# A change to a kernel

A Trainium2 kernel in raw Bass. Each change is traced through the code before it is run; then its result is given, and at the end why.

## The inputs

From the reference program:

~~~python
D_MODEL = 1024
BATCH = 1
SEQ = 1024
DEPTH = 1
SSM_WIDTH = D_MODEL // 2
SSM_GROUP = 16
SSM_GROUPS = SSM_WIDTH // SSM_GROUP
SSM_STATE = 64
N_HEADS = 8
HEAD_DIM = 64
ATTN_WIDTH = N_HEADS * HEAD_DIM
KV_DIM = HEAD_DIM
IDX_HEADS = 4
IDX_DIM = 64
INDEX_TOPK = 256
Q_BLOCK = 128
N_BRANCH = 2
D_FF = -(-8 * D_MODEL // (3 * 256)) * 256
RMS_EPS = 1e-6
DT_MIN = 1e-3
DT_MAX = 1e-1
IN_SIZES = (SSM_WIDTH, ATTN_WIDTH, KV_DIM, KV_DIM, IDX_HEADS * IDX_DIM, IDX_DIM, IDX_HEADS, N_BRANCH * D_MODEL)
IN_COLS = sum(IN_SIZES)
IN_SPLITS = tuple(int(s) for s in np.cumsum(IN_SIZES)[:-1])
DEPTH_2 = 2
SSD_HEAD_DIM = 64
SSD_WIDTH = D_MODEL
SSD_HEADS = SSD_WIDTH // SSD_HEAD_DIM
SSD_GROUPS = 4
SSD_STATE = 128
SSD_CONV = 4
SSD_CHUNK = 128
SSD_CONV_CH = SSD_WIDTH + 2 * SSD_GROUPS * SSD_STATE
DA_QK_DIM = 64
DA_V_DIM = 128
DA_HEADS = D_MODEL // DA_V_DIM
DA_QK_WIDTH = DA_HEADS * 2 * DA_QK_DIM
DA_WIDTH = DA_HEADS * DA_V_DIM
REL_BUCKETS = 32
REL_MAX_DIST = 128
def setup_inputs(seed=0):
    out = dict(first_inputs(seed))
    for name, value in second_inputs(seed + 1).items():
        if name != "x":
            out[name + "_2"] = value
    return out
def setup_inputs(seed=0):
    import zlib
    import numpy as np
    out = dict(_drawn_inputs(seed))
    spreads = {}
    factors = {'norm1_g': 3.127,
     'A_re': 8.0,
     'B_re': 3.105,
     'B_im': 3.172,
     'C_re': 3.15,
     'C_im': 3.205,
     'b_glu': 8.0,
     'q_norm_g': 8.0,
     'k_norm_g': 8.0,
     'idx_k_norm_g': 6.019}
    for name, (base, spread) in spreads.items():
        noise = np.random.default_rng([zlib.crc32(name.encode()), seed]).standard_normal(out[name].shape)
        drawn = base * np.exp(spread * noise) if base else spread * noise
        out[name] = __import__('jax').numpy.asarray(drawn.astype(out[name].dtype))
    for name, factor in factors.items():
        out[name] = (out[name] * factor).astype(out[name].dtype)
    return out
~~~

## The kernel

This version passes the check below. Parts that the changes do not touch are left out, as marked.

~~~python
from contextlib import ExitStack
import numpy as np
import concourse.bass as bass
from concourse import mybir
from concourse.alu_op_type import AluOpType as ALU
F32 = mybir.dt.float32
F32R = mybir.dt.float32r
U32 = mybir.dt.uint32
ACT = mybir.ActivationFunctionType
AX = mybir.AxisListType
P = 128
L = 1024
D = 1024
TT = L // P
KD = D // P
NC = 512
EPS = 1e-6
DMA = 16
HUGE = 1e30
class Place:
    left = []
    def __init__(self, nc, tag):
        self.nc, self.tag, self.ctx, self.signals, self.numbers = nc, tag, ExitStack(), ExitStack(), []
        self.cleared = []
# ... lines 25 to 28 left out
        for place in self.cleared:
# ... lines 30 to 33 left out
    def close(self):
        self.__exit__(None, None, None)
# ... lines 36 to 46 left out
    def sb(self, name, shape, dt=F32, side="left"):
        return self.ctx.enter_context(self.nc.sbuf_tensor(f"{self.tag}_{name}", shape, dt, side=side))
    def ps(self, name, shape, dt=F32):
        return self.ctx.enter_context(self.nc.psum_tensor(f"{self.tag}_{name}", shape, dt))
    def sem(self, name):
        sem = self.signals.enter_context(self.nc.semaphore(f"{self.tag}_{name}"))
        self.numbers.append(sem.num)
        return sem
# ... lines 55 to 57 left out
    def __init__(self, eng, sem):
        self.eng, self.sem, self.base, self.n = eng, sem, 0, 0
# ... lines 60 to 92 left out
def make_identity(nc, ident):
    with Place(nc, "id") as pl:
        zero = pl.sem("zeroed")
        made = pl.sem("made")
        with nc.Block(no_gpsimd_drain=True) as block:
            @block.gpsimd
            def _(pool):
                pool.memset(ident[:, :], 0.0).then_inc(zero, 1)
                pool.wait_ge(zero, 1)
                pool.affine_select(out=ident[:, :], in_=ident[:, :], compare_op=ALU.not_equal, fill=1.0,
# ... lines 103 to 110 stand in the diff
    def load(self, eng, sem):
        at = 0
        for src in self.loads:
            n = src.shape[1]
            eng.dma_start(self.raw[:, :, at:at + n], src.rearrange("(k p) n -> p k n", p=P)).then_inc(sem, DMA)
            at += n
class FirstItems:
    def __init__(self, nc, tag, AT, W, n=2, room=None, shared=None):
        self.n, self.AT, self.W = n, AT, W
        self.spare_sa, self.spare_sw = [], []
        self.place = pl = Place(nc, tag).__enter__()
        if room is None:
            self.a = pl.sb("a", [P, 2, NC], side="right") if shared is None else shared.a
            self.w = pl.sb("w", [P, 2, D], side="right") if shared is None else shared.w
            self.sa = [pl.sb(f"sa{i}", [P, 2, NC], F32R, side="right") for i in range(n)]
            self.sw = [pl.sb(f"sw{i}", [P, 2, D], F32R, side="right") for i in range(n)]
        else:
            rounded, self.w, self.a = room
            flat = rounded[:, :, :, :].rearrange("p a k l -> p (a k l)")
# ... lines 130 to 133 left out
        self.split = pl.sem("item_split")
# ... lines 135 to 149 left out
    def close(self):
        self.place.close()
class FirstTiles:
    def __init__(self, AT, W, place, raw_a, raw_w, flat):
        self.n, self.AT, self.W = len(raw_a), AT, W
        self.ahead, self.early = [], 0
        self.place, self.flat = place, flat
        self.a, self.w = raw_a, raw_w
        n = self.n
        self.sa = [flat[:, i * D:(i + 1) * D].rearrange("p (a n) -> p a n", a=2) for i in range(n)]
        self.sw = [flat[:, (n + i) * D:(n + i + 1) * D].rearrange("p (a n) -> p a n", a=2) for i in range(n)]
        self.loaded = [place.sem(f"item_loaded{i}") for i in range(n)]
        self.rounded = place.sem("item_rounded")
        self.split = place.sem("item_split")
# ... lines 164 to 192 left out
    def close(self):
        self.place.close()
def tiles_of(flat, n=None):
# ... lines 196 to 210 left out
class SevenProducts:
    EARLY = (0, 1, 4, 5)
    RING = 6
    def __init__(self, pl, begun, following, loads, chunks):
        self.B = {n: pl.sb(f"X_{n}", [P, 2, KH, NC], F32R) for n in ("B22", "T1", "T2")}
# ... lines 216 to 220 left out
        self.raw = pl.sb("raw", [P, KD, 2 * P])
# ... lines 222 to 228 left out
        self.loads, self.order = loads, product_order(chunks)
# ... lines 230 to 244 left out
    def load(self, eng, sem):
        for u, src in enumerate(self.loads):
            eng.dma_start(self.raw[:, :, u * P:(u + 1) * P], src.rearrange("(k p) n -> p k n", p=P)).then_inc(sem, DMA)
    def source(self, raw, name):
        if name in STATIONARY:
            k, n = STATIONARY[name]
            return raw[:, k:k + KH, n:n + P]
        return self.sums[:, SUMS.index(name), :, :]
    def add(self, eng, raw, i):
        a11, a12, a21, a22 = (raw[:, k:k + KH, n:n + P] for n in (0, P) for k in (0, KH))
        s2, s1, s3, s4 = (self.sums[:, q, :, :] for q in range(4))
# ... lines 256 to 267 stand in the diff
        g_ld = pl.sem("gain_loaded")
        pre_ld = pl.sem("first_loaded")
        pre_hi = pl.sem("first_rounded")
        pre_lo = pl.sem("first_split")
        squared = pl.sem("squares_summed")
        mean = pl.sem("mean_ready")
        root = pl.sem("root_ready")
        inv = pl.sem("inverse_ready")
        diag = pl.sem("diagonals_ready")
        turned = pl.sem("features_turned")
        hi = pl.sem("hi_stored")
        lo = pl.sem("lo_stored")
        with nc.Block(no_gpsimd_drain=True) as block:
            @block.sync
            def _(sp):
                for t in range(TT):
                    sp.dma_start(xin[:, t, :], x[t * P:(t + 1) * P, :]).then_inc(ld[t], DMA)
                    if t == 1:
                        sp.dma_start(gc[:, :], g.rearrange("(k p) -> p k", p=P),
                                     allow_slow_non_contiguous=True).then_inc(g_ld, DMA)
# ... lines 288 to 290 left out
            def _(act):
                def root_of(p):
                    act.wait_ge(mean, p + 1)
                    act.activation(st[:, 2, p * HT:(p + 1) * HT], st[:, 1, p * HT:(p + 1) * HT], ACT.Sqrt).then_inc(root, 1)
                def upper(p, k):
                    act.wait_ge(turned, p * KD + k + 1)
                    act.activation(XT[:, 0, k, p * NC:(p + 1) * NC], pT[:, k, :], ACT.Copy,
                                   scale=gc[:, k:k + 1]).then_inc(hi, 1)
                for t in range(TT):
                    act.wait_ge(ld[t], DMA)
                    if t:
                        act.wait_ge(squared, t)
                    act.activation(sq[:, :], xin[:, t, :], ACT.Square, accum_out=st[:, 0, t:t + 1]).then_inc(squared, 1)
                    if t == HT:
                        root_of(0)
                        act.wait_ge(g_ld, DMA)
# ... lines 307 to 357 left out
S_GROUPS, S_CH, S_N = 32, 16, 64
S_J = S_GROUPS // 2
# ... lines 360 to 362 left out
S_E, S_CP = 2 * S_J * S_C, 2 * S_J * (S_T + 1) * S_CH
class StateSpace:
    def __init__(self, pl, late, src):
# ... lines 366 to 381 left out
        self.loads = 2
# ... lines 383 to 386 left out
    def cmul(self, eng, ln, o, a, b, shape, neg=False, at0=0):
# ... lines 388 to 395 left out
        ln(eng.tensor_tensor(v, a[1], b[0], ALU.mult))
        if neg:
# ... lines 398 to 406 stand in the diff
        width = min(NC, seg[0].shape[1])
        for i in range(seg[0].shape[1] // width):
            chunks.append((seg, i * width, width))
    N = len(chunks) * G
    at, PW, cB, CP, Wn, E = ss.at, ss.PW, ss.cB, ss.CP, ss.Wn, ss.E
    shape = (P, S_J, S_CH)
# ... lines 413 to 426 stand in the diff
        pool_chain = pl.sem("pool")
        phase_in = pl.sem("phase_argument_ready")
        phase = pl.sem("phase_ready")
        e_made = pl.sem("decays_made")
# ... lines 431 to 437 stand in the diff
                def load(c):
                    seg, col, width = chunks[c]
                    if c >= 2:
# ... lines 441 to 446 stand in the diff
                    (seg, col, width), g = chunks[i // G], i % G
                    sp.dma_start(seg[1][g * P:(g + 1) * P, col:col + width], stage[:, b, :width]).then_inc(out_st[b], DMA)
                    if i == G - 2:
                        sp.wait_ge(e_made, 1)
                        sp.dma_start(kept["E"], ss.wide[:, 0:S_E]).then_inc(e_st, DMA)
# ... lines 452 to 463 stand in the diff
                def split_weights(c):
# ... lines 465 to 468 left out
                    dve.tensor_copy(ws[c % 2][:, 0, :, :width], raw[:, :, :width]).then_inc(rounded, 1)
                    dve.wait_ge(rounded, c)
                    dve.tensor_tensor(ws[c % 2][:, 1, :, :width], raw[:, :, :width], ws[c % 2][:, 0, :, :width].bitcast(F32),
# ... lines 472 to 489 left out
                dve.wait_ge(ss.loaded, ss.loads * DMA)
# ... lines 491 to 585 left out
            def _(act):
                for i in range(N):
# ... lines 588 to 592 left out
                    act.activation(stage[:, b, :width], acc[:, b, :width], seg[3]).then_inc(moved, 1)
                    if i == 1:
                        act.wait_ge(phase_in, 1)
                        act.activation(at["sn"], at["r"], ACT.Sin).then_inc(phase, 1)
                        act.activation(at["cs"], at["h"], ACT.Sin).then_inc(phase, 1)
# ... lines 598 to 603 stand in the diff
                    ss.cmul(pool, link, (Wn[:, 0, :, s, :], Wn[:, 1, :, s, :]), (cB[:, 0, :, :], cB[:, 1, :, :]),
                            [wide_of(q) for q in pw(S_T - 1 - s)], shape, at0=ss.half)
MADE = ("P5", "P7", "P4", "P6")
REDUCED = ("P1", "P2", "P6", "P5", "P7", "P3", "P4")
INTO = {"P1": (0, 0, 0), "P2": (1, 0, 0), "P6": (0, 0, 1), "P5": (1, 1, 1), "P7": (0, 1, 1), "P3": (1, 0, 1), "P4": (0, 1, 0)}
def reduce_blocks(nc, tag, AT, W, TW, res, out, g, begun, spare, long, short, turns=None, XT=None, pre=None, after=(), sums_stored=(), room=None, banks=None):
    K = W.shape[0]
    KP = K // P // 2
    NP = len(REDUCED)
    N = NP * KP
    NS, R = 4, 8
    final = XT is None
    F0 = begun.n
    items = [(name, k) for name in REDUCED for k in range(KP)]
    place = {item: i for i, item in enumerate(items)}
# ... lines 619 to 629 left out
    loads = [0] * N
    for j in range(F0, N):
        loads[j] = (j >= A0) * (1 + (items[j][0] in ("P1", "P2", "P4"))) + 2 * len(early_at.get(j, [])) + (j in late_at) + (j in part_at)
    with Place(nc, tag) as pl:
        y = pl.sb("y", [P, TT, D])
        sq = pl.sb("sq", [P, D]) if room is None else room
        st = pl.sb("st", [P, 6, TT])
        if final:
            gb = pl.sb("gb", [P, D])
        else:
            dg = pl.sb("dg", [P, TT, P])
            gc = pl.sb("gc", [P, KD])
# ... lines 642 to 656 left out
        g_ld = pl.sem("gain_loaded")
# ... lines 658 to 661 left out
        split = pl.sem("item_split")
# ... lines 663 to 665 left out
        squared = pl.sem("squares_summed")
        joined = pl.sem("half_squares_joined")
        mean = pl.sem("mean_ready")
        root = pl.sem("root_ready")
        inv = pl.sem("inverse_ready")
        out_st = pl.store_sem("out_stored")
# ... lines 672 to 681 left out
        def rows(k, second):
            return slice((second * KP + k) * P, (second * KP + k + 1) * P)
# ... lines 684 to 801 left out
                def root_of(p):
                    act.wait_ge(mean, p + 1)
                    act.activation(st[:, 2, p * HT:(p + 1) * HT], st[:, 1, p * HT:(p + 1) * HT], ACT.Sqrt).then_inc(root, 1)
# ... lines 805 to 868 left out
                def mean_of(p):
                    s = slice(p * HT, (p + 1) * HT)
                    if p:
                        dve.wait_ge(squared, TT + HT)
                        dve.tensor_tensor(st[:, 0, s], st[:, 4, s], st[:, 5, s], ALU.add).then_inc(joined, 1)
                        dve.wait_ge(joined, 1)
                    else:
                        dve.wait_ge(squared, HT)
                    dve.tensor_scalar(st[:, 1, s], st[:, 0, s], 1.0 / D, EPS, ALU.mult, ALU.add).then_inc(mean, 1)
# ... lines 878 to 886 left out
                def scale(t):
                    dve.scalar_tensor_tensor(y[:, t, :], y[:, t, :], st[:, 3, t:t + 1], gb[:, :], ALU.mult,
                                             ALU.mult).then_inc(scaled, 1)
# ... lines 890 to 934 left out
                def store(t):
                    if final:
                        pool.wait_ge(scaled, t + 1)
                    else:
                        pool.wait_ge(added, added_to("P4", t - HT) if t >= HT else added_to("P3", t))
                    pool.dma_start(out[t * P:(t + 1) * P, :], y[:, t, :]).then_inc(out_st, DMA)
# ... lines 941 to 954 left out
    N = 2 * KT
# ... lines 956 to 961 left out
        sq = pl.sb("sq", [P, D])
        st = pl.sb("st", [P, 4, TT])
        acc = pl.ps("acc", [P, HT, 2, NC])
        pT = acc[:, :, :, :].rearrange("p t h n -> p (t h) n")
        ld = [pl.sem(f"item_loaded{s}") for s in range(2)]
        res_ld = pl.store_sem("residual_loaded")
        g_ld = pl.sem("gain_loaded")
# ... lines 969 to 974 left out
        squared = pl.sem("squares_summed")
        mean = pl.sem("mean_ready")
        root = pl.sem("root_ready")
        inv = pl.sem("inverse_ready")
        out_st = [pl.store_sem(f"out_stored{q}") for q in range(2)]
        dg = pl.sb("dg", [P, TT, P])
        gc = pl.sb("gc", [P, KD])
        diag = pl.sem("diagonals_ready")
        turned = pl.sem("features_turned")
        early = pl.sem("first_half_moved")
        early_lo = pl.sem("first_half_split")
        late = pl.sem("second_half_moved")
# ... lines 987 to 1060 left out
                def root_of(p):
                    act.wait_ge(mean, p + 1)
                    act.activation(st[:, 2, p * HT:(p + 1) * HT], st[:, 1, p * HT:(p + 1) * HT], ACT.Sqrt).then_inc(root, 1)
# ... lines 1064 to 1111 left out
                def mean_of(p):
                    s = slice(p * HT, (p + 1) * HT)
                    dve.wait_ge(squared, (p + 1) * HT)
                    dve.tensor_scalar(st[:, 1, s], st[:, 0, s], 1.0 / D, EPS, ALU.mult, ALU.add).then_inc(mean, 1)
# ... lines 1116 to 1167 left out
                def store(t):
                    pool.wait_ge(added, t + 1)
                    pool.dma_start(out[t * P:(t + 1) * P, :], y[:, t, :]).then_inc(out_st[t // HT], DMA)
# ... lines 1171 to 1195 left out
    R = X7.RING
# ... lines 1197 to 1202 left out
        p1, u2, u3, gate0 = (pl.sb(n, [P, NC]) for n in ("p1", "u2", "u3", "gate0"))
# ... lines 1204 to 1218 left out
        split = pl.sem("operand_split")
# ... lines 1220 to 1230 left out
        out_st = [pl.store_sem(f"out_stored{s}") for s in range(2)]
# ... lines 1232 to 1467 left out
def merge_branches(nc, tag, ysT, yaT, Ws, Wa, gT, mT, begun, first_raw, ahead):
    KS = 4
    G = 2 * KD
    with Place(nc, tag) as pl:
        raw = first_raw.rearrange("p (t k) n -> p t k n", t=2)
# ... lines 1473 to 1480 left out
        split = pl.sem("operand_split")
        g_ld = [pl.sem(f"gates_loaded{s}") for s in range(2)]
# ... lines 1483 to 1486 left out
        out_st = [pl.sem(f"out_stored{s}") for s in range(2)]
        src = [(t, x, b, k) for b in range(2) for k in range(KS) for t, x in (((ysT, yaT)[b], y), ((Ws, Wa)[b], w))]
        with nc.Block(no_gpsimd_drain=True) as block:
# ... lines 1490 to 1528 left out
            def _(dve):
                for i, (_, t, b, k) in enumerate(src):
                    dve.wait_ge(rounded, i + 1)
                    dve.tensor_tensor(t[:, b, 1, k], raw[:, i % 2, k], t[:, b, 0, k].bitcast(F32), ALU.subtract).then_inc(split, 1)
                for i in range(G):
                    s = i % 2
                    dve.wait_ge(summed, i + 1)
                    dve.wait_ge(g_ld[s], (i // 2 + 1) * 2 * DMA)
# ... lines 1537 to 1551 left out
            def _(act):
                for i, (_, t, b, k) in enumerate(src):
                    act.wait_ge(raw_ld[i], DMA)
                    act.activation(t[:, b, 0, k], raw[:, i % 2, k], ACT.Copy).then_inc(rounded, 1)
# ... lines 1556 to 1563 left out
A_H, A_D = 8, 64
I_H = 4
TOPK = 256
Q0, K0, V0, QI0, KI0, WI0 = 512, 1024, 1088, 1152, 1408, 1472
GONE = -3e38
# ... lines 1569 to 1598 stand in the diff
        out_st = [pl.sem(f"scan_stored{b}") for b in range(B)]
# ... lines 1600 to 1609 stand in the diff
                    if i % 2 == 0:
                        sp.dma_start(kept["WT"][:, n * NC:(n + 1) * NC], stage[:, b, :]).then_inc(out_st[b], DMA)
# ... lines 1612 to 1651 stand in the diff
                    if i >= B:
                        act.wait_ge(out_st[b], i // B * DMA)
                    if i % 2 == 0:
# ... lines 1655 to 1703 stand in the diff
                    n, b = i // 2, i % B
                    if i >= B:
                        pe.wait_ge(moved, i - B + 1)
                    for q in range(4):
                        if i % 2 == 0:
                            mm = pe.transpose(acc[:, b, q * P:(q + 1) * P],
                                              ss.Wn[:, n // 4, (n % 4) * 4 + q, :, :].rearrange("p s q -> p (s q)"), ident[:, :])
                            continue
                        j, rows = 4 * (n // 2) + q, slice((n % 2) * S_N, (n % 2 + 1) * S_N)
                        for c in range(2):
# ... lines 1714 to 1728 stand in the diff
    width = [(qb + 1) * P for qb in range(TOPK // P, TT)]
    bits = [1 << (SEARCH_BITS - 1 - i) for i in range(SEARCH_BITS)]
# ... lines 1731 to 1734 left out
def masks_and_gates(nc, tag, F, wi, M, XT, Wg, gT, constants):
    FIRST = TOPK // P
    CW, G, B = 2 * P, 4, 4
    chunks = Wg.shape[1] // CW
    blocks = list(range(FIRST, TT))
    NB = len(blocks)
    ON_ACT = (NB - 2, NB - 1)
# ... lines 1742 to 1749 left out
    with Place(nc, tag) as pl:
# ... lines 1751 to 1757 left out
        stage = pl.sb("stage", [P, B, NC])
# ... lines 1759 to 1780 left out
        split = pl.sem("w_split")
        summed = pl.sem("group_summed")
        moved = pl.sem("group_moved")
        out_st = [pl.sem(f"out_stored{b}") for b in range(B)]
# ... lines 1785 to 1972 left out
    N = 2 * TT
# ... lines 1974 to 1976 left out
    place = {}
# ... lines 1978 to 1987 left out
        S = pl.sb("S", [P, 3, L])
# ... lines 1989 to 2022 left out
        turned = pl.sem("exp_transposed")
# ... lines 2024 to 2028 left out
        out_st = [pl.store_sem(f"out_stored{q}") for q in range(2)]
# ... lines 2030 to 2375 left out
                def move(n):
                    q, qb, a = n // 2, n % N // 2, n % 2
                    act.wait_ge(turned, n + 1)
                    if q >= 2:
                        act.wait_ge(summed, q - 1)
                    act.activation(ET[:, q % 2, 0:qb + 1, a, :], pE[:, 0:qb + 1, :], ACT.Copy).then_inc(moved, 1)
# ... lines 2382 to 2454 left out
    G, B = 8, 4
# ... lines 2456 to 2466 left out
    R = 5
# ... lines 2468 to 2471 left out
        stage = pl.sb("stage", [P, B, NC])
# ... lines 2473 to 2500 left out
        p1, u2, u3 = (stage[:, q, :] for q in range(3))
        bank = pl.ps("bank", [P, 8, NC])
# ... lines 2503 to 2505 left out
        rows = bank[:, 6:8, :]
        pT = bank[:, 6:8, :].rearrange("p b (k n) -> p (b k) n", n=P)
        w_ld = [pl.sem(f"w_loaded{s}") for s in range(2)]
        rounded = pl.sem("w_rounded")
        split = pl.sem("w_split")
        summed = pl.sem("group_summed")
        moved = pl.sem("group_moved")
        out_st = [pl.store_sem(f"out_stored{b}") for b in range(B)]
# ... lines 2514 to 2519 left out
        turned = pl.sem("tile_turned")
        kept = pl.sem("tokens_moved")
# ... lines 2522 to 2526 left out
        row = pl.sem("row_summed")
# ... lines 2528 to 3014 left out
        self.place = pl = Place(nc, tag).__enter__()
        self.parameters = ((0, dt_bias), (1, A_log), (3, D_skip))
        self.tri, self.neg, self.ones = (pl.sb(n, [P, P], side="right") for n in ("tri", "neg", "ones"))
# ... lines 3018 to 3029 left out
        self.flat = [self.pr[:, k, :, :].rearrange("p c h -> p (c h)") for k in range(6)]
# ... lines 3031 to 3086 left out
    def close(self):
        self.place.close()
class AttentionStart:
    def __init__(self, nc, tag, qkT, vg, skew):
        self.qkT, self.vg, self.skew = qkT, vg, skew
        self.place = pl = Place(nc, tag).__enter__()
        self.near = pl.sb("near", [P, D_H, NEAR], side="right")
        self.X = pl.sb("X", [P, 2, 6, L], F32R, side="right")
        self.VG = [pl.sb("VG0", [P, 2, TT, D_V], side="right")]
        self.near_ld = pl.sem("near_loaded")
        self.x_ld = [pl.store_sem(f"parts_loaded{s}") for s in range(2)]
        self.v_ld = [pl.sem(f"values_loaded{s}") for s in range(2)]
        self.g_ld = [pl.sem(f"gates_loaded{s}") for s in range(2)]
# ... lines 3100 to 3120 left out
    def close(self):
        self.place.close()
# ... lines 3123 to 3148 left out
        pT = pl.ps("pT", [P, 4, P])
# ... lines 3150 to 3155 left out
        xs = pl.sem("decayed_x_ready")
# ... lines 3157 to 3168 left out
        sq = pl.sem("squares_summed")
# ... lines 3170 to 3175 left out
        out_st = [pl.sem(f"out_stored{s}") for s in range(2)]
# ... lines 3177 to 3200 left out
                def store(c):
                    sp.wait_ge(ev, 2 * c + 2)
                    sp.dma_start(yT[:, c * P:(c + 1) * P].rearrange("(k p) l -> p k l", p=P), YT[:, c % 2, :, :]).then_inc(out_st[c % 2], DMA)
# ... lines 3204 to 3337 left out
                def squares(c):
                    act.wait_ge(y2, c + 1)
                    if c:
                        act.wait_ge(sq, c)
                    act.activation(SQ[:, :], Y[:, c % 2, :], ACT.Square, accum_out=sm[:, c % 2, 0:1]).then_inc(sq, 1)
# ... lines 3343 to 3345 left out
                def move(c, h):
                    if c >= 2 and h == 0:
                        act.wait_ge(out_st[c % 2], c // 2 * DMA)
                    act.wait_ge(tr, 2 * c + h + 1)
                    act.activation(YT[:, c % 2, 4 * h:4 * h + 4, :], pT[:, :, :], ACT.Copy).then_inc(ev, 1)
# ... lines 3351 to 3437 left out
    N = 2 * TT
# ... lines 3439 to 3442 left out
        near_ld, x_ld, v_ld, g_ld = start.near_ld, start.x_ld, start.v_ld, start.g_ld
        B = pl.sb("B", [P, 2, L])
        S = pl.sb("S", [P, 2, 2, L])
# ... lines 3446 to 3470 left out
        turned = pl.sem("turned")
        moved = pl.sem("moved")
        summed = pl.sem("values_summed")
        kept = pl.sem("output_kept")
# ... lines 3475 to 3483 left out
        out_st = pl.store_sem("out_stored")
# ... lines 3485 to 3507 left out
                def store(h):
                    pool.wait_ge(h_mv, (h + 1) * PIECES + 1)
                    pool.dma_start(yT[bass.ds(h * P, P), :], YT[:, :, :].rearrange("p a b -> p (a b)")).then_inc(out_st, DMA)
                    if h + 1 < D_H:
                        pool.wait_ge(out_st, (h + 1) * DMA)
                        pool.sem_inc(yt_free, 1)
# ... lines 3514 to 3631 left out
                def squares(h, s, i):
                    half = slice(i * HT, (i + 1) * HT)
                    dve.wait_ge(kept, h * TT + (i + 1) * HT + 2)
                    dve.tensor_tensor(junk[:, :, :], O[:, s, half, :], O[:, s, half, :], ALU.mult).then_inc(sqd, 1)
                    dve.wait_ge(sqd, 4 * h + 2 * i + 1)
                    dve.tensor_reduce(hs[:, s, 0, half], junk[:, :, :], AX.X, ALU.add).then_inc(sqd, 1)
                    dve.wait_ge(sqd, 4 * h + 2 * i + 2)
# ... lines 3639 to 3699 left out
                def move(h, qb):
                    m = h * TT + qb
                    act.wait_ge(turned, m + 3)
                    act.wait_ge(summed, m + 1)
                    act.activation(ET[:, qb % 2, 0:qb + 1, :], pE[:, 0:qb + 1, :], ACT.Copy).then_inc(moved, 1)
# ... lines 3705 to 3758 left out
def odd_recurrence(nc, tag, XT, W, lower, masks, norm_w, ident, yT, pre, begun, KE, banks):
# ... lines 3760 to 3782 left out
        A, B, Cs, Pn = kind(n)
# ... lines 3784 to 3789 left out
    with Place(nc, tag) as pl:
        raw = pre.raw
# ... lines 3792 to 3794 left out
        ones = pl.sb("ones", [P, P])
        nw = pl.sb("nw", [P, 1])
        Q = pl.sb("Q", [P, 2, L])
        F = pl.sb("F", [P, 3, L])
        V = pl.sb("V", [P, 2, C, R_D])
        G = pl.sb("G", [P, 2, C, R_D])
# ... lines 3801 to 3821 left out
        split = pl.sem("w_split")
# ... lines 3823 to 3849 left out
        out_st = pl.store_sem("out_stored")
# ... lines 3851 to 3866 left out
        with nc.Block(no_gpsimd_drain=True) as block:
# ... lines 3868 to 4096 left out
                def move(key, dst):
                    k = turns[key]
                    act.wait_ge(tr, k + 1)
                    if key[0] == "O":
                        act.activation(dst[:, 0::2, :], pK[:, 0::2, :], ACT.Copy, scale=nw[:, :])
                        act.activation(dst[:, 1::2, ::-1], pK[:, 1::2, :], ACT.Copy, scale=nw[:, :]).then_inc(tm, 1)
                    else:
                        act.activation(dst, pK[:, :, :], ACT.Copy).then_inc(tm, 1)
# ... lines 4105 to 4163 left out
            def _(pool):
# ... lines 4165 to 4188 left out
                def step(n, j):
# ... lines 4190 to 4193 left out
                    if A and j == 0:
                        if n:
                            pool.wait_ge(tr, turns["K", n - 1, 1] + 1)
                        for e in range(2):
                            b, edge = parity(BB[:, s, :], e), (P - 1) * (1 - e)
                            last = pool.tensor_tensor(parity(KE[:, :], e), b[:, :, edge:edge + 1].to_broadcast([P, C // 2, P]), b,
                                                      ALU.subtract)
                        last.then_inc(bl, 1)
# ... lines 4202 to 4216 left out
Z_AT, XBC_AT, DT_AT = 0, X2, X2 + XB2 + G2 * N2
# ... lines 4218 to 4220 left out
def build_program(nc, a, out):
    def scratch(name, *shape):
        return nc.dram_tensor(name, shape, F32, kind="Internal").ap()
    p1 = scratch("first_projection", L, WI0 + I_H)
    kept = {"E": scratch("scan_decays", P, S_E), "m8": scratch("scan_radius", P, S_J), "CP": scratch("scan_out", P, S_CP),
# ... lines 4226 to 4230 left out
    xbt, bcT = scratch("x_b", L, 2 * X2), scratch("b_c", 2 * G2 * N2, L)
    qkT = tuple(nc.dram_tensor(n, (2 * D, L), F32R, kind="Internal").ap() for n in ("q_k_hi", "q_k_lo"))
    vg, skew = scratch("v_g", L, 2 * D), scratch("skew", P * D_H * SKEW)
    yT, x3 = scratch("y_even", 2 * D, L), scratch("x3", L, D)
    yhT = scratch("y_odd", R_W, L)
    TW = [scratch(f"weight_sums_{n}", a[n].shape[1] // 2, 4 * NC) for n in ("w_ffn_down", "even_w_out_2", "odd_w_out_2")]
    Place.left = []
    with ExitStack() as ctx:
        ident = ctx.enter_context(nc.sbuf_tensor("ident", [P, P], F32))
        make_identity(nc, ident)
        s5 = {n: a[n][0] for n in ("D_skip", "w_glu", "b_glu")}
        w = a["w_in"][0]
# ... lines 4243 to 4263 stand in the diff
                ahead = [merge_place.sem(f"raw_loaded{i}") for i in range(7)]
                attend_and_scan(nc, "aa", F, V, M, ident, yaT, p1, s5, kept, ysT, a["w_proj_ssm"][0], ahead)
        begun = FirstItems(nc, "out1_first", mT, a["w_out"][0], 1)
        merge_branches(nc, "merge", ysT, yaT, a["w_proj_ssm"][0], a["w_proj_attn"][0], gT, mT, begun, F, ahead)
        merge_place.close()
        down_place = Place(nc, "down_first").__enter__()
        raw_w = tiles_of(begun.w[:, :, :].rearrange("p a n -> p (a n)"))
        following = FirstTiles(hT, a["w_ffn_down"][0], down_place, tiles_of(begun.a[:, :, :].rearrange("p a n -> p (a n)")) + raw_w[3:],
                               raw_w[:3], down_place.sb("split", [P, 6 * D], F32R, side="right"))
        with Place(nc, "ffn") as pl:
# ... lines 4274 to 4278 left out
            stored, sums_stored = swiglu_up(nc, "up", X7, a["w_ffn_gate"][0], a["w_ffn_up"][0], hT, begun,
# ... lines 4280 to 4289 left out
        with Place(nc, "l1") as pl:
            XT = pl.sb("XT", [P, 2, KD, L], F32R)
            pre = FirstChunk(pl, NC, [e[:, Z_AT:Z_AT + NC]])
# ... lines 4293 to 4307 left out
        raw = tiles_of(out2_place.sb("raw", [P, 6 * NC], side="right"))
# ... lines 4309 to 4315 left out
        banks = ctx.enter_context(nc.psum_tensor("banks", [P, 8, NC], F32))
        stored = diff_attend(nc, "da", attention, far, lam, a["subln_w_2"][0], ident, flip, yT[X2:X2 + D, :], begun, banks)
# ... lines 4318 to 4320 left out
            XT = pl.sb("XT", [P, 2, KD, L], F32R)
# ... lines 4322 to 4346 left out
    rows = [arrays.pop(n).reshape(S_J, P).T for n in ("A_re", "A_im")]
# ... lines 4348 to 4362 left out
~~~

## The check

Each version is built for the chip and then run in the instruction-level simulator with its race detector on. The run must end, and the outputs must be finite and agree with the reference within bounds. A version can fail by a data race, a semaphore race, a deadlock, NaN or inf, wrong values, a read of memory that it has not written, or a refusal by the build. The simulator fills memory that was never written with NaN and refuses most reads of bytes that still belong to an earlier tile. The race detector takes semaphore waits and drains, with what follows from them, as order. Queue order serves between TensorE's matmuls and transposes, except in the row-tile case below; on another engine it does not order a compute instruction's write after an earlier compute instruction's read, whatever the distance. It also counts as data races, when nothing orders them, two engines on one PSUM bank and 32-partition quadrant, reads included; two matmuls from different row tiles of one tiling mode into one bank and quadrant; and two Pool instructions in which different Q7 cores both read or both write the same 16 partitions, the cores being counted from each operand's start partition. A wait on an engine's compute instruction covers its earlier compute instructions. Most reads of SBUF or PSUM bytes last written under another tensor's name are refused, padding included.

## Change 1, to the kernel above

~~~diff
--- before.py
+++ after.py
@@ -103,8 +103,8 @@
                                    base=0, pattern=[[-1, P]], channel_multiplier=1).then_inc(made, 1)
                 pool.wait_ge(made, 1)
 class FirstChunk:
-    def __init__(self, pl, cols, loads):
-        self.raw = pl.sb("first_raw", [P, KD, cols])
+    def __init__(self, pl, cols, loads, raw=None):
+        self.raw = pl.sb("first_raw", [P, KD, cols]) if raw is None else raw
         self.ws = pl.sb("first_ws", [P, 2, KD, cols], F32R)
         self.loads, self.cols = loads, cols
         assert sum(src.shape[1] for src in loads) == cols
@@ -256,12 +256,12 @@
         out, x, y, op = ((s3, a21, a11, ALU.subtract), (s2, a22, s3, ALU.add), (s1, a21, a22, ALU.add),
                          (s4, a12, s2, ALU.subtract))[i]
         return eng.tensor_tensor(out, x, y, op)
-def input_norm(nc, tag, x, g, XT, ident, pre, ss):
+def input_norm(nc, tag, x, g, XT, ident, pre, ss, scratch):
     with Place(nc, tag) as pl:
         xin = pl.sb("xin", [P, TT, D])
-        sq = pl.sb("sq", [P, D])
+        sq = scratch[:, 0:2, :].rearrange("p a n -> p (a n)")
         st = pl.sb("st", [P, 4, TT])
-        dg = pl.sb("dg", [P, TT, P])
+        dg = scratch[:, 2:4, :].rearrange("p a (t n) -> p (a t) n", n=P)
         gc = pl.sb("gc", [P, KD])
         pT = pl.ps("pT", [P, KD, NC])
         ld = [pl.sem(f"x_loaded{t}") for t in range(TT)]
@@ -398,9 +398,37 @@
             ln(eng.scalar_tensor_tensor(o[1], u, -1.0, v, ALU.mult, ALU.subtract))
         else:
             ln(eng.tensor_tensor(o[1], u, v, ALU.add))
+class HeadRows:
+    EARLY, WIDTH = 4, 964
+    def __init__(self, place, gains):
+        self.gains, self.place = gains, place
+        self.raw = place.sb("first_raw", [P, KD, NC], side="right")
+        self.stage = place.sb("stage", [P, 4, NC], side="right")
+        self.gain = place.sb("gc", [P, 8], side="right")
+        flat = self.raw[:, :, :].rearrange("p k n -> p (k n)")
+        self.rows = [flat[:, t * self.WIDTH:(t + 1) * self.WIDTH] for t in range(self.EARLY)]
+        self.ones = place.sem("gains_set")
+        self.g_ld = place.sem("gains_loaded")
+        self.ld = [place.sem(f"rows_loaded{t}") for t in range(TT)]
+        self.out_st = [place.sem(f"projection_stored{b}") for b in range(4)]
+        self.cp_st = place.sem("outputs_stored")
+    def load_gains(self, sp):
+        sp.wait_ge(self.ones, 1)
+        for c0, n, g in ((0, 4, self.gains[0]), (4, 1, self.gains[1]), (7, 1, self.gains[2])):
+            for q in range(2):
+                for c in range(c0, c0 + n):
+                    sp.dma_start(self.gain[q * A_D:(q + 1) * A_D, c:c + 1], g.rearrange("(d o) -> d o", o=1),
+                                 allow_slow_non_contiguous=True).then_inc(self.g_ld, DMA)
+    def load_row(self, sp, p1, t):
+        sp.wait_ge(self.out_st[t % 4], ((8 + t) // 4 + 1) * DMA)
+        sp.dma_start(self.rows[t], p1[t * P:(t + 1) * P, Q0:Q0 + self.WIDTH]).then_inc(self.ld[t], DMA)
+    def wait_stores(self, sp, groups):
+        for b in range(4):
+            sp.wait_ge(self.out_st[b], groups // 4 * DMA)
+        sp.wait_ge(self.cp_st, DMA)
 def wide_of(q):
     return q.unsqueeze(2).to_broadcast([P, S_J, S_CH])
-def first_projection(nc, tag, XT, segments, pre, ss, kept):
+def first_projection(nc, tag, XT, segments, pre, ss, kept, head, p1):
     G, B = 8, 4
     chunks = []
     for seg in segments:
@@ -413,14 +441,12 @@
     def pw(k):
         return PW[:, 0, k, :], PW[:, 1, k, :]
     with Place(nc, tag) as pl:
-        raw = pre.raw
+        raw, stage, out_st, cp_st = pre.raw, head.stage, head.out_st, head.cp_st
         ws = [pre.ws, pl.sb("ws", [P, 2, KD, NC], F32R)]
-        stage = pl.sb("stage", [P, B, NC])
         acc = pl.ps("acc", [P, B, NC])
         w_ld = pl.sem("w_loaded")
         rounded = pl.sem("w_rounded")
         split = pl.sem("w_split")
-        out_st = [pl.sem(f"out_stored{b}") for b in range(B)]
         summed = pl.sem("group_summed")
         moved = pl.sem("group_moved")
         chain = pl.sem("dve")
@@ -431,7 +457,6 @@
         e_st = pl.sem("decays_stored")
         powers = pl.sem("powers_ready")
         cp_made = pl.sem("outputs_made")
-        cp_st = pl.sem("outputs_stored")
         with nc.Block(no_gpsimd_drain=True) as block:
             @block.sync
             def _(sp):
@@ -441,6 +466,7 @@
                         sp.wait_ge(split, c - 1)
                     sp.dma_start(raw[:, :, :width], seg[0].rearrange("(k p) n -> p k n", p=P)[:, :, col:col + width]).then_inc(w_ld, DMA)
                 load(1)
+                head.load_gains(sp)
                 for i in range(N):
                     b = i % B
                     sp.wait_ge(moved, i + 1)
@@ -452,12 +478,13 @@
                         sp.dma_start(kept["m8"], at["m8"]).then_inc(e_st, DMA)
                     if i % G == G - 1 and i // G + 2 < len(chunks):
                         load(i // G + 2)
+                    if i == 2 * G:
+                        sp.wait_ge(split, 2)
+                        for t in range(head.EARLY):
+                            head.load_row(sp, p1, t)
                     if i == N - 1:
                         sp.wait_ge(cp_made, 1)
                         sp.dma_start(kept["CP"], ss.wide[:, :]).then_inc(cp_st, DMA)
-                for b in range(B):
-                    sp.wait_ge(out_st[b], N // B * DMA)
-                sp.wait_ge(cp_st, DMA)
             @block.vector
             def _(dve):
                 link = Link(dve, chain)
@@ -598,6 +625,7 @@
             @block.gpsimd
             def _(pool):
                 pl.clear_left(pool)
+                pool.memset(head.gain[:, :], 1.0).then_inc(head.ones, 1)
                 link = Link(pool, pool_chain)
                 pool.wait_ge(powers, 1)
                 for s in range(S_T):
@@ -1569,30 +1597,31 @@
 UNSEEN = -1e37
 def mask_at(qb):
     return P * (qb * (qb + 1) // 2)
-def sparse_prepare(nc, tag, p1, gains, F, V, wi, ident, ss, kept):
-    R = WI0 + I_H - Q0
+def sparse_prepare(nc, tag, p1, head, F, V, wi, ident, ss, kept):
     NH = A_H + 2
     B = 4
+    ON_ACT = 4
     with Place(nc, tag) as pl:
-        row = pl.sb("row", [P, 2, R])
+        late_rows = pl.sb("row", [P, TT - head.EARLY, head.WIDTH])
+        head.rows += [late_rows[:, i, :] for i in range(TT - head.EARLY)]
         xs = pl.sb("xs", [P, 2, 8, P])
         sq = pl.sb("sq", [P, 2, NH, A_D])
         st = pl.sb("st", [P, 2, 4, NH])
-        gc = pl.sb("gc", [P, 8])
         stage = pl.sb("stage", [P, B, NC])
         pT = pl.ps("pT", [P, 2, 8, P])
         acc = pl.ps("acc", [P, B, NC])
-        ld = [pl.sem(f"rows_loaded{s}") for s in range(2)]
-        g_ld = pl.sem("gains_loaded")
+        row, ld, gc = head.rows, head.ld, head.gain
         ones = pl.sem("ones_ready")
         squared = pl.sem("squared")
         mean = pl.sem("mean_ready")
         root = pl.sem("root_ready")
         copied = pl.sem("raw_columns_copied")
+        kept_v = pl.sem("values_copied")
         inv = pl.sem("inverse_ready")
         scaled = pl.sem("rows_scaled")
         turned = pl.sem("rows_transposed")
         stored = pl.sem("features_stored")
+        stored_act = pl.sem("first_features_stored")
         chain = pl.sem("dve")
         made = pl.sem("scan_group_made")
         moved = pl.sem("scan_group_moved")
@@ -1600,10 +1629,6 @@
         with nc.Block(no_gpsimd_drain=True) as block:
             @block.sync
             def _(sp):
-                def rows(t):
-                    if t >= 2:
-                        sp.wait_ge(scaled, t - 1)
-                    sp.dma_start(row[:, t % 2, :], p1[t * P:(t + 1) * P, Q0:Q0 + R]).then_inc(ld[t % 2], DMA)
                 def store(i):
                     n, b = i // 2, i % B
                     sp.wait_ge(moved, i + 1)
@@ -1612,40 +1637,42 @@
                     else:
                         g = 8 * (n // 2) + n % 2
                         sp.dma_start(kept["K"][:, g:g + 7:2, :], stage[0:S_CH, b, :].rearrange("p (g m) -> p g m", m=P)).then_inc(out_st[b], DMA)
-                rows(0)
-                rows(1)
-                sp.wait_ge(ones, 1)
-                for c0, n, g in ((0, 4, gains[0]), (4, 1, gains[1]), (7, 1, gains[2])):
-                    for q in range(2):
-                        for c in range(c0, c0 + n):
-                            sp.dma_start(gc[q * A_D:(q + 1) * A_D, c:c + 1], g.rearrange("(d o) -> d o", o=1),
-                                         allow_slow_non_contiguous=True).then_inc(g_ld, DMA)
-                for t in range(2, TT):
-                    rows(t)
-                    store(2 * t - 4)
-                    store(2 * t - 3)
-                for i in range(2 * TT - 4, 2 * TT):
+                for t in range(head.EARLY, TT):
+                    head.load_row(sp, p1, t)
+                for i in range(2 * TT):
                     store(i)
+                head.wait_stores(sp, 3 * TT)
                 for b in range(B):
                     sp.wait_ge(out_st[b], 2 * TT // B * DMA)
             @block.gpsimd
             def _(pool):
                 pl.clear_left(pool)
-                pool.memset(gc[:, :], 1.0).then_inc(ones, 1)
+                pool.memset(V[:, :, A_D:2 * A_D], 1.0).then_inc(ones, 1)
                 pool.wait_ge(ones, 1)
-                pool.memset(V[:, :, A_D:2 * A_D], 1.0).then_inc(ones, 1)
-                pool.wait_ge(ones, 2)
                 for t in range(TT):
                     s = t % 2
-                    pool.wait_ge(ld[s], (t // 2 + 1) * DMA)
+                    pool.wait_ge(ld[t], DMA)
                     if t >= 2:
-                        pool.wait_ge(mean, t - 1)
-                    for q0, n, c in ((0, A_H, 0), (A_H, 1, K0 - Q0), (A_H + 1, 1, KI0 - Q0)):
-                        v = row[:, s, c:c + n * A_D].rearrange("p (h d) -> p h d", d=A_D)
-                        last = pool.tensor_tensor(sq[:, s, q0:q0 + n, :], v, v, ALU.mult)
-                    last.then_inc(squared, 1)
+                        pool.wait_ge(turned, t - 1)
+                    pool.tensor_copy(xs[:, s, 5:7, :], row[t][:, QI0 - Q0:KI0 - Q0].rearrange("p (a b) -> p a b", b=P)).then_inc(copied, 1)
+                    pool.tensor_copy(V[:, t:t + 1, 0:A_D], row[t][:, V0 - Q0:QI0 - Q0].unsqueeze(1))
+                    pool.tensor_scalar(wi[:, t, :], row[t][:, WI0 - Q0:WI0 - Q0 + I_H], I_H ** -0.5 * A_D ** -0.5, None,
+                                       ALU.mult).then_inc(kept_v, 1)
+                pool.wait_ge(kept_v, TT)
             @block.scalar
             def _(act):
+                def squares(t):
+                    s = t % 2
+                    act.wait_ge(ld[t], DMA)
+                    if t >= 2:
+                        act.wait_ge(mean, t - 1)
+                    for q0, n, c in ((0, A_H, 0), (A_H, 1, K0 - Q0), (A_H + 1, 1, KI0 - Q0)):
+                        v = row[t][:, c:c + n * A_D].rearrange("p (h d) -> p h d", d=A_D)
+                        last = act.activation(sq[:, s, q0:q0 + n, :], v, ACT.Square)
+                    last.then_inc(squared, 1)
+                def root_of(t):
+                    act.wait_ge(mean, t + 1)
+                    act.activation(st[:, t % 2, 2, :], st[:, t % 2, 1, :], ACT.Sqrt).then_inc(root, 1)
                 def move(i):
                     b = i % B
                     act.wait_ge(made, i + 1)
@@ -1655,49 +1682,60 @@
                         act.activation(stage[:, b, :], acc[:, b, :], ACT.Copy).then_inc(moved, 1)
                     else:
                         act.activation(stage[0:S_CH, b, :], acc[0:S_CH, b, :], ACT.Copy).then_inc(moved, 1)
+                def features(t):
+                    act.wait_ge(turned, t + 1)
+                    if t == 0:
+                        act.wait_ge(head.g_ld, 12 * DMA)
+                    for k in range(ON_ACT):
+                        last = act.activation(F[:, k, t * P:(t + 1) * P], pT[:, t % 2, k, :], ACT.Copy, scale=gc[:, k:k + 1])
+                    last.then_inc(stored_act, 1)
+                squares(0)
+                squares(1)
+                root_of(0)
+                root_of(1)
                 for t in range(TT):
-                    s = t % 2
-                    act.wait_ge(ld[s], (t // 2 + 1) * DMA)
-                    if t >= 2:
-                        act.wait_ge(turned, t - 1)
-                    act.activation(xs[:, s, 5:7, :], row[:, s, QI0 - Q0:KI0 - Q0].rearrange("p (a b) -> p a b", b=P),
-                                   ACT.Copy)
-                    act.activation(V[:, t:t + 1, 0:A_D], row[:, s, V0 - Q0:QI0 - Q0].unsqueeze(1), ACT.Copy)
-                    act.activation(wi[:, t:t + 1, :], row[:, s, WI0 - Q0:R].unsqueeze(1), ACT.Copy,
-                                   scale=I_H ** -0.5 * A_D ** -0.5).then_inc(copied, 1)
-                    act.wait_ge(mean, t + 1)
-                    act.activation(st[:, s, 2, :], st[:, s, 1, :], ACT.Sqrt).then_inc(root, 1)
-                    if t:
-                        move(2 * t - 2)
-                        move(2 * t - 1)
-                move(2 * TT - 2)
-                move(2 * TT - 1)
+                    if t + 2 < TT:
+                        squares(t + 2)
+                    move(2 * t)
+                    move(2 * t + 1)
+                    features(t)
+                    if t + 2 < TT:
+                        root_of(t + 2)
             @block.vector
             def _(dve):
                 link = Link(dve, chain)
-                for t in range(TT):
+                def mean_of(t):
                     s = t % 2
                     dve.wait_ge(squared, t + 1)
                     link(dve.tensor_reduce(st[:, s, 0, :], sq[:, s, :, :], AX.X, ALU.add))
                     dve.tensor_scalar(st[:, s, 1, :], st[:, s, 0, :], 1.0 / A_D, EPS, ALU.mult, ALU.add).then_inc(mean, 1)
+                def scale(t):
+                    s = t % 2
                     dve.wait_ge(root, t + 1)
                     dve.reciprocal(st[:, s, 3, :], st[:, s, 2, :]).then_inc(inv, 1)
                     dve.wait_ge(inv, t + 1)
                     if t >= 2:
                         dve.wait_ge(turned, t - 1)
-                    dve.wait_ge(copied, t + 1)
                     for q0, n, c, o in ((0, A_H, 0, 0), (A_H, 1, K0 - Q0, 4), (A_H, 1, K0 - Q0, 4.5),
                                         (A_H + 1, 1, KI0 - Q0, 7), (A_H + 1, 1, KI0 - Q0, 7.5)):
                         dst = xs[:, s, :, :].rearrange("p a b -> p (a b)")[:, int(o * P):int(o * P) + n * A_D]
                         last = dve.tensor_tensor(dst.rearrange("p (h d) -> p h d", d=A_D),
-                                                 row[:, s, c:c + n * A_D].rearrange("p (h d) -> p h d", d=A_D),
+                                                 row[t][:, c:c + n * A_D].rearrange("p (h d) -> p h d", d=A_D),
                                                  st[:, s, 3, q0:q0 + n].unsqueeze(2).to_broadcast([P, n, A_D]), ALU.mult)
                     last.then_inc(scaled, 1)
+                def features(t):
                     dve.wait_ge(turned, t + 1)
                     if t == 0:
-                        dve.wait_ge(g_ld, 12 * DMA)
-                    dve.tensor_tensor(F[:, :, t * P:(t + 1) * P], pT[:, s, :, :],
-                                      gc[:, :].unsqueeze(2).to_broadcast([P, 8, P]), ALU.mult).then_inc(stored, 1)
+                        dve.wait_ge(head.g_ld, 12 * DMA)
+                    dve.tensor_tensor(F[:, ON_ACT:8, t * P:(t + 1) * P], pT[:, t % 2, ON_ACT:8, :],
+                                      gc[:, ON_ACT:8].unsqueeze(2).to_broadcast([P, 8 - ON_ACT, P]), ALU.mult).then_inc(stored, 1)
+                mean_of(0)
+                mean_of(1)
+                for t in range(TT):
+                    scale(t)
+                    if t + 2 < TT:
+                        mean_of(t + 2)
+                    features(t)
             @block.tensor
             def _(pe):
                 def scan_group(i):
@@ -1714,15 +1752,20 @@
                             mm = pe.matmul(acc[0:S_CH, b, q * P:(q + 1) * P], ss.cB[rows, c, j, :], ss.CP[rows, c, j, 0:S_T, :],
                                            start=c == 0, stop=c == 1)
                     mm.then_inc(made, 1)
+                scan_group(0)
+                scan_group(1)
                 for t in range(TT):
                     pe.wait_ge(scaled, t + 1)
+                    pe.wait_ge(copied, t + 1)
                     if t >= 2:
                         pe.wait_ge(stored, t - 1)
+                        pe.wait_ge(stored_act, t - 1)
                     for k in range(8):
                         last = pe.transpose(pT[:, t % 2, k, :], xs[:, t % 2, k, :], ident[:, :])
                     last.then_inc(turned, 1)
-                    scan_group(2 * t)
-                    scan_group(2 * t + 1)
+                    if t + 1 < TT:
+                        scan_group(2 * t + 2)
+                        scan_group(2 * t + 3)
 SEARCH_BITS = 31
 def search_constants():
     by_act = [qb >= TT - 2 for qb in range(TOPK // P, TT)]
@@ -4243,21 +4286,23 @@
         with ExitStack() as first:
             XT = first.enter_context(nc.sbuf_tensor("l0_XT", [P, 2, KD, L], F32R, side="right"))
             late = Place(nc, "l0s").__enter__()
+            head = HeadRows(late, (a["q_norm_g"][0], a["k_norm_g"][0], a["idx_k_norm_g"][0]))
             with Place(nc, "l0w") as pw:
-                pre = FirstChunk(pw, NC, [w[:, 0:NC]])
+                pre = FirstChunk(pw, NC, [w[:, NC:2 * NC]], head.raw)
                 ss = StateSpace(pw, late, a["s_parameters"])
-                input_norm(nc, "l0_norm", a["x"][0], a["norm1_g"][0], XT, ident, pre, ss)
-                first_projection(nc, "in", XT, ((w[:, 0:2 * NC], p1[:, 0:2 * NC], False, ACT.Copy),
-                                                (w[:, 2 * NC:WI0 + I_H], p1[:, 2 * NC:WI0 + I_H], False, ACT.Copy)), pre,
-                                 ss, kept)
+                input_norm(nc, "l0_norm", a["x"][0], a["norm1_g"][0], XT, ident, pre, ss, head.stage)
+                first_projection(nc, "in", XT, ((w[:, NC:2 * NC], p1[:, NC:2 * NC], False, ACT.Copy),
+                                                (w[:, 2 * NC:WI0 + I_H], p1[:, 2 * NC:WI0 + I_H], False, ACT.Copy),
+                                                (w[:, 0:NC], p1[:, 0:NC], False, ACT.Copy)), pre,
+                                 ss, kept, head, p1)
             merge_place = Place(nc, "merge_first").__enter__()
             F = merge_place.sb("F", [P, 8, L])
             with Place(nc, "att") as pa:
                 V = pa.sb("V", [P, TT, 2 * A_D])
                 wi = pa.sb("wi", [P, TT, I_H])
+                sparse_prepare(nc, "ap", p1, head, F, V, wi, ident, ss, kept)
+                late.close()
                 M = pa.sb("M", [P, mask_at(TT)])
-                sparse_prepare(nc, "ap", p1, (a["q_norm_g"][0], a["k_norm_g"][0], a["idx_k_norm_g"][0]), F, V, wi, ident, ss, kept)
-                late.close()
                 masks_and_gates(nc, "am", F, wi, M, XT, w[:, WI0 + I_H:], gT,
                                 a["search_constants"])
                 first.close()
~~~

### Trace

1. The hunks, in diff order.
- `FirstChunk` takes an optional `raw`.
- `input_norm` puts `sq` and `dg` into `scratch`, which is `head.stage`.
- New `HeadRows` in `late`, on the right side: `first_raw` [P,8,512], `stage` [P,4,512], `gc` [P,8], and semaphores for ones, gains, eight rows, four stores and CP.
- `first_projection` uses head's `stage`, `out_st` and `cp_st`, loads the gains, loads four rows at `i == 2 * G`, and loses its closing waits. Pool memsets the gains.
- `sparse_prepare` uses eight separate rows. Squares move to ScalarE, the copies into `xs`, `V` and `wi` move to Pool, features are split between ScalarE and VectorE, and scan groups run one tile ahead.
- The call site reorders the chunks, and `M` is allocated after `late.close()`.

2. Scratch shapes. `scratch[:, 0:2, :]` flattens to [P,1024], the old `sq`. `scratch[:, 2:4, :]` as `(a t) n` with n=128 is [P,8,128], the old `dg`. The halves are disjoint, and both are F32. The projection's ScalarE writes the stage only in the next block, under the same tensor name. This closes.

3. Chunk order. The segments have widths 512, 452 and 512, so there are three chunks and N = 24. Chunk 0 is w[:, 512:1024], the columns `pre` now loads. Chunk 1 uses `raw[:, :, :452]`, chunk 2 the full width. At i=7 `load(2)` is issued behind `sp.wait_ge(split, 1)`; at i=15 the index is 3 and nothing loads. This is consistent.

4. Do the early row loads overwrite `raw` while chunk 2 is still being split? Four rows of 964 make 3856 of 4096 floats. `sp.wait_ge(split, 2)` comes first. `load(2)` waiting for `split` 1 shows that chunk 1 brings it to 1, so 2 means chunk 2's subtraction is done; the rounding copy precedes it on VectorE. Group 16's matmul needs that split anyway, so there is no cycle.

5. Do the row loads see finished p1 data? Row t needs columns 512..1475, from groups t and 8+t. For t=0 the wait is `out_st[0]` >= (8//4+1)*16 = 48: stores 0, 4 and 8. For t=3 it is `out_st[3]` >= 48: stores 3, 7 and 11. For t=7 it is 64 on b=3: stores 3, 7, 11 and 15.
The Trainium skill's DMA page warns that two DMAs in flight on one semaphore can fill each other's count. Here store i+4 follows `moved`, and `stage[:, b]` is reused. The stage-reuse wait stands in unprinted lines 588 to 592, which the diff leaves alone, and the stores alternate over four semaphores as before. Chunk 2's stores touch columns 0..511, disjoint from the rows.

6. Removed closing waits. `wait_stores(sp, 3 * TT)` waits 24//4*16 = 96 on each of four semaphores, six stores each, then `cp_st` 16. `late` stays open until `sparse_prepare` returns, so stage and semaphores live. CP is stored from `ss.wide`. `ss.CP` is read in `sparse_prepare` after `pw` closes, so CP cannot lie in `pw`; the allocation of `wide` itself is not printed, and its store size S_CP matches CP's. Nothing printed overwrites it before `cp_st`. The later readers of p1 and kept come after this block.

7. Gains. The memset covers [P,8] and increments `ones`; SP waits 1 before its 12 column DMAs. Both feature readers wait `12 * DMA`, which is the total. Columns 5 and 6 keep the memset value and are ordered through the same chain.

8. Space. During the projection, 16 KiB of `raw` and 8 KiB of `stage` only move sides, with 32 bytes extra. In `sparse_prepare`, `M` (18432 bytes) leaves, while `raw` (16384), head's `stage` (8192) and 7712 more row bytes come: about 13.9 KB growth. The visible sum: XT 65536, head 24608, Wn 16384, CP 18432, cB 2048, ident 512, F 32768, V 4096, wi 128, rows 15424, xs 8192, sq 5120, st 320, stage 8192, together 201760 against about 212992. This fits, though other members of `late` are unprinted.

9. The `xs` ring. Pool writes 5:7, VectorE 0..4.5 and 7, so the slots are disjoint. Both wait `turned` >= t-1 for t>=2, so the transposes of t-2 are done. The PE waits both `scaled` and `copied` at t+1. All 1024 columns are written before the transpose reads them.

10. Does VectorE read `row[t]` without a load wait? `mean_of(t)` waits `squared` t+1, whose ScalarE producer waited `ld[t]`. This precedes `scale(t)`.

11. `st` and `sq` reuse on one engine. `squares(2)` waits `mean` 1, after the reduce of tile 0. `mean_of(2)` writes slots 0 and 1 of `st` after `scale(0)` waited `root` 1, so Sqrt 0 has read slot 1, and ScalarE in turn had waited `mean`, which VectorE's read of slot 0 increments. `root_of(2)` follows ScalarE's `features(0)`, where `turned` 1 implies `scaled` 1, thus the reciprocal of tile 0 is done. The reciprocal of tile 2 follows VectorE's `features(0)` with the same wait, so the reads of `st[:, 0, 3]` are complete.

12. PSUM. `pT` gives each slot two banks: k 0..3 and 4..7. ScalarE reads the first, VectorE the second, so they never share a bank. The PE rewrites a slot only after both `stored` and `stored_act` reach t-1. `acc` has one bank per b, guarded by `moved`. Odd scan groups at b=1 use rows 0..63 and at b=3 rows 64..127, so row tiles do not mix in a bank.

13. Deadlock trial. Scan groups 0 and 1 need nothing new. ScalarE does squares 0, 1, roots 0, 1, squares 2 (`mean` 1), moves 0, 1, then `features(0)`. VectorE does means 0, 1, `scale(0)`, `mean_of(2)` (`squared` 3, issued before ScalarE's moves), `features(0)`. The PE at t=0 needs `scaled` 1 and `copied` 1. `root_of(2)` needs `mean` 3, already given. At t=2, `move(4)` needs group 4, issued after the transposes of t=1, and store 0, which SP issues once its row loads are out. At t=6 groups 14 and 15 are issued, and t=7 moves them. It ends.

14. Pool operands. All are SBUF: copies from row columns 640..895, 576..639 and 960..963. `V`'s ones and values are disjoint columns. `pool.wait_ge(kept_v, TT)` covers the Pool writes before the undrained block end. The `None` second scalar is a form whose builder rule is not visible; nothing printed speaks against it.

15. Weighing: no fault follows from the printed lines. The riskiest new access is the early row load into the weight buffer from p1 while the projection still runs, closed by `sp.wait_ge(split, 2)` and the wait in `load_row`. Unprinted space and semaphore handling leave some doubt; the forecast is a pass.

Verdict before the run: it passes the check (chance of passing: 84 in 100).

### Result

The version passed the check. It also gave the right result on a Trainium2 chip.

## Why change 1 passed

A near version failed with a data race:

~~~text
PsumBankConflict: PSUM bank conflict (core 0): DVE READ(ap_pT) and the earlier Activation READ(ap_pT) both use PSUM bank 0, partitions 0-31, and nothing orders them: the earlier instruction is Activation instruction #70 and engine DVE is only synchronized with Activation instructions through #67.
Prior Instruction I-1786 : ACT Activation wait:S[l0s_gains_loaded]>=192 out=[dt.float32@merge_first_F_set:[[8192, 128], [1, 128]]] in=[dt.float32@ap_pT_set:[[2048, 128], [1, 128]], 0, dt.float32@l0s_gc_set:[[8, 128], [1, 1]], 0] func=ActivationFunctionType.Copy 
[cut]
~~~

From that version to this one:

~~~diff
--- before.py
+++ after.py
@@ -1601,5 +1601,5 @@
     NH = A_H + 2
     B = 4
-    ON_ACT = 2
+    ON_ACT = 4
     with Place(nc, tag) as pl:
         late_rows = pl.sb("row", [P, TT - head.EARLY, head.WIDTH])
~~~

In the skill's PSUM page and the message alike, two engines may not be in one 2 KiB PSUM bank and quadrant at once, reads included. The change lets ScalarE and VectorE empty the same `pT` slot, both released by `turned` (at tile 0 also by the gain loads), with no wait between them.

Each `pT[:, t % 2, k, :]` is 128 floats, 512 bytes, so four fill a bank. `ON_ACT = 4` gives ScalarE k 0..3 and VectorE `pT[:, t % 2, ON_ACT:8, :]`, k 4..7. The split falls exactly on the bank boundary, so the engines need no order between them.

With `ON_ACT = 2`, VectorE read k 2..7, and k 2 and 3 share the first bank with ScalarE's k 0 and 1. The message reports this: "DVE READ(ap_pT)" against "the earlier Activation READ(ap_pT)", "PSUM bank 0, partitions 0-31". The Activation instruction carries `l0s_gains_loaded` >= 192, the 12 * 16 wait made only at t == 0, so it is tile 0's first feature copy.

Before the change one VectorE instruction read all eight k, so no second reader existed. The PSUM page says such a read pair raises a collision on trn2; no chip run of the near version is shown.

The trace in hindsight. Step 12 decided it: k 0..3 and 4..7 are separate banks, "so they never share a bank". Step 15 named the early row load as riskiest, while the near version broke at the split of step 12. Steps 5, 6 and 8 leaned on left-out lines: the stage-reuse wait, where `ss.wide` lies, and the other members of `late`. Step 14 left the `None` scalar open. The build and the simulator pass settle the space and the `None` operand, and for the simulator the order of the stores and CP; the chip run gave the right result.

To carry over. When a PSUM read is split between ScalarE and VectorE with no wait between them, compute the byte offset of the split and check that it falls on a 2 KiB bank boundary, since two reads in one bank and quadrant collide.
